# A change to a kernel

A Trainium2 kernel in Tile. Each change is traced through the code before it is run; then its result is given, and at the end why.

## The inputs

From the reference program:

~~~python
D_MODEL = 1024
BATCH = 1
SEQ = 1024
DEPTH = 1
MIX_WIDTH = D_MODEL
HG_WIDTH = MIX_WIDTH // 2
HG_HEAD_DIM = 128
HG_HEADS = HG_WIDTH // HG_HEAD_DIM
GL_WIDTH = MIX_WIDTH - HG_WIDTH
GL_HEADS = 4
GL_DV = GL_WIDTH // GL_HEADS
GL_DK = GL_DV // 2
GL_QK = GL_HEADS * GL_DK
GATE_RANK = 16
GATE_TAU = 16.0
CHUNK = 16
N_GROUPS = 8
EXPERTS_PER_GROUP = 8
N_EXPERTS = N_GROUPS * EXPERTS_PER_GROUP
TOP_K = 2
D_EXPERT = D_MODEL // 2
MOE_BLOCK = 128
DEEPNORM_ALPHA = (2.0 * DEPTH) ** 0.25
DEEPNORM_BETA = (8.0 * DEPTH) ** -0.25
LN_EPS = 1e-5
IN_SPLITS = (HG_WIDTH, HG_WIDTH, HG_WIDTH, HG_WIDTH, GL_QK, GL_QK, GL_WIDTH, GATE_RANK, GL_WIDTH)
IN_COLS = sum(IN_SPLITS)
kernel_name = 'hymba_hgrn2_gla_hmoe_deepnorm'
_drawn_inputs = setup_inputs
def setup_inputs(seed: int = 0) -> dict:
    key = jax.random.key(seed)
    ks = jax.random.split(key, 20)
    L = DEPTH
    f32 = jnp.float32
    def nrm(k, shape, scale):
        return jax.random.normal(k, shape, f32) * scale
    col_scale = jnp.concatenate([jnp.full((n,), DEEPNORM_BETA if i in (2, 6) else 1.0, f32)
                                 for i, n in enumerate(IN_SPLITS)])
    return {
        'x': nrm(ks[0], (BATCH, SEQ, D_MODEL), 1.0),
        'w_in': nrm(ks[1], (L, D_MODEL, IN_COLS), D_MODEL ** -0.5) * col_scale,
        'w_a2': nrm(ks[2], (L, GATE_RANK, GL_QK), GATE_RANK ** -0.5),
        'b_a': nrm(ks[3], (L, GL_QK), 0.1),
        'lb_logits': nrm(ks[4], (L + 1, HG_WIDTH), 0.5),
        'norm_h': 1.0 + nrm(ks[5], (L, HG_WIDTH), 0.02),
        'norm_g': 1.0 + nrm(ks[6], (L, GL_WIDTH), 0.02),
        'w_out': nrm(ks[7], (L, MIX_WIDTH, D_MODEL), MIX_WIDTH ** -0.5 * DEEPNORM_BETA),
        'ln1_g': 1.0 + nrm(ks[8], (L, D_MODEL), 0.02),
        'ln1_b': nrm(ks[9], (L, D_MODEL), 0.02),
        'w_group_router': nrm(ks[10], (L, D_MODEL, N_GROUPS), D_MODEL ** -0.5),
        'w_expert_router': nrm(ks[11], (L, D_MODEL, N_EXPERTS), D_MODEL ** -0.5),
        'w_gate': nrm(ks[12], (L, N_EXPERTS, D_MODEL, D_EXPERT), D_MODEL ** -0.5 * DEEPNORM_BETA),
        'w_up': nrm(ks[13], (L, N_EXPERTS, D_MODEL, D_EXPERT), D_MODEL ** -0.5 * DEEPNORM_BETA),
        'w_down': nrm(ks[14], (L, N_EXPERTS, D_EXPERT, D_MODEL), D_EXPERT ** -0.5 * DEEPNORM_BETA),
        'ln2_g': 1.0 + nrm(ks[15], (L, D_MODEL), 0.02),
        'ln2_b': nrm(ks[16], (L, D_MODEL), 0.02),
    }
def setup_inputs(seed=0):
    import zlib
    import numpy as np
    out = dict(_drawn_inputs(seed))
    spreads = {}
    factors = {'w_a2': 2.684,
     'b_a': 6.441,
     'norm_h': 8.0,
     'norm_g': 8.0,
     'ln1_g': 2.947,
     'ln1_b': 2.803,
     'ln2_g': 2.863,
     'ln2_b': 2.858}
    for name, (base, spread) in spreads.items():
        noise = np.random.default_rng([zlib.crc32(name.encode()), seed]).standard_normal(out[name].shape)
        drawn = base * np.exp(spread * noise) if base else spread * noise
        out[name] = __import__('jax').numpy.asarray(drawn.astype(out[name].dtype))
    for name, factor in factors.items():
        out[name] = (out[name] * factor).astype(out[name].dtype)
    return out
~~~

## The kernel

This version passes the check below. Parts that the changes do not touch are left out, as marked.

~~~python
from contextlib import ExitStack
from types import SimpleNamespace
import numpy as np
import concourse.bass as bass
import concourse.tile as tile
from concourse import mybir
from concourse._compat import with_exitstack
F32 = mybir.dt.float32
F32R = mybir.dt.float32r
BF = mybir.dt.bfloat16
I32 = mybir.dt.int32
AF = mybir.ActivationFunctionType
OP = mybir.AluOpType
AX = mybir.AxisListType
PSUM = bass.MemoryType.PSUM
T = 1024
D = 1024
NT = T // 128
KT = D // 128
NH = 8
NE = 64
FF = 512
CAP = 64
GP = 4
NG = NE // (2 * GP)
# ... lines 26 to 49 left out
def mixer_moe_kernel(ctx: ExitStack, tc: tile.TileContext, x_in, xT_in, wf_in, wv_in, wvg_in, wa2_in,
                     cols_in, wout_in, ln_in, wr_in, wg_in, wu_in, wd_in, const_in, out):
    nc = tc.nc
    npair = NE // 2
    V, S, G, PE = nc.vector, nc.scalar, nc.gpsimd, nc.tensor
# ... lines 55 to 59 left out
    ident = cst[:, C_ID:C_ID + 128]
# ... lines 61 to 68 left out
        V.tensor_scalar(ve, var, EPS, None, op0=OP.add)
        y = pool.tile([128, n], F32, name=nm + "y", **pad)
        t = pool.tile([128, n], F32, name=nm + "t", **pad)
        V.tensor_scalar(t.bitcast(I32), ve.bitcast(I32), 1, None, op0=OP.logical_shift_right)
        V.tensor_scalar(y.bitcast(I32), t.bitcast(I32), -1.0, float(0x5F3759DF), op0=OP.mult, op1=OP.add)
        for _ in range(3):
# ... lines 75 to 78 left out
    def after(a, b, reason, kind=mybir.DependencyClass.Sync):
        tc.add_manual_dep(a.ins, b.ins.name, mybir.DependencyInfo(kind, mybir.DependencyReason.DATA), reason=reason)
    def order(a, b, reason):
        after(a, b, reason, mybir.DependencyClass.NoSync)
# ... lines 83 to 97 left out
    small = gl.enter_context(tc.tile_pool(name="small", bufs=2))
# ... lines 99 to 114 left out
    def weights(i, parts=2):
# ... lines 116 to 230 left out
    def first_blocks():
# ... lines 232 to 236 left out
        def ks(i, parts=2):
            return slice(i * KT // parts, (i + 1) * KT // parts)
        def load_x(E, q, i, parts=2):
            E.dma_start(xr[q][:, ks(i, parts)], xT_in[q][:, ks(i, parts)])
# ... lines 241 to 247 left out
        def upper(q, i, parts, copy):
            return copy(xh[:, ks(i, parts), q * 128:q * 128 + 128], xr[q][:, ks(i, parts)])
        def lower(q, i, parts):
            ts = slice(q * 128, q * 128 + 128)
            return V.tensor_tensor(xl[:, ks(i, parts), ts], xr[q][:, ks(i, parts)], xh[:, ks(i, parts), ts], OP.subtract)
# ... lines 253 to 265 left out
        for i in range(2):
            split_w(0, i)
            for q in range(4):
                up = upper(q, i, 2, S.copy if q < 2 else V.tensor_copy)
                if q == 1 and i == 0:
                    early_x = up
            c = split_w(1, i)
            if i == 0:
                order(c, early_x, "x goes first")
        for i in range(2):
            for q in range(4):
                order(lower(q, i, 2), up, "the upper parts go first")
# ... lines 278 to 280 left out
        banks = [[ps_proj.tile([128, 512], F32, name="pp") for _ in range(2)] for _ in range(2)]
        def products(n, w, k, own, cs=slice(0, 512)):
            hi, lo = wts[w]
            ts = slice(n * 512 + cs.start, n * 512 + cs.stop)
            if own:
                PE.matmul(banks[n][w][:, cs], hi[:, k], xh[:, k, ts], start=(k == 0 and cs.start == 0), stop=False)
                PE.matmul(banks[n][w][:, cs], lo[:, k], xh[:, k, ts], start=False, stop=False)
            else:
                PE.matmul(banks[n][w], hi[:, k], xl[:, k, ts], start=False, stop=(k == KT - 1))
                if k == KT - 1:
                    out_ = queue[w][1](banks[n][w], ts)
                    if n == w == 0:
                        order(out_, cast, "x goes first")
        for c0, c1 in ((0, 128), (128, 256), (256, 512)):
            for k in range(KT)[ks(0)]:
                products(0, 0, k, True, slice(c0, c1))
        for own in (True, False):
            for i in range(2):
                for w in range(own and i == 0, 2):
                    for k in range(KT)[ks(i)]:
                        products(0, w, k, own)
        for w in range(2):
            for own in (True, False):
                for k in range(KT):
                    products(1, w, k, own)
        done[0] = 2
        weights(2)
    def setup():
# ... lines 309 to 327 left out
        for t_ in Ab:
            G.memset(t_, 0.0)
        G.memset(ones, 1.0)
# ... lines 331 to 334 left out
    def prepare(u):
# ... lines 336 to 339 left out
        if u < 4:
            V.tensor_scalar(k, k, oml[:, u:u + 1], lb[:, u:u + 1], op0=OP.mult, op1=OP.add)
            S.activation(lg, k, AF.Ln)
            yield
            V.tensor_scalar(k, k, -1.0, 1.0, op0=OP.mult, op1=OP.add)
        else:
# ... lines 346 to 348 left out
            for n in range(4):
# ... lines 350 to 355 left out
                if n % 2:
                    yield
            S.activation(e, e, AF.Exp, scale=-1.0)
            S.activation(e, e, AF.Ln, bias=1.0)
            G.tensor_tensor(lg, lg, e, OP.subtract)
        yield
        for c in range(NT):
            cs = slice(c * 128, (c + 1) * 128)
            V.tensor_tensor_scan(P[:, cs], ones, lg[:, cs], 0.0, OP.mult, OP.add)
            if c % 2:
                yield
    def second(a, li):
        return a.rearrange("p c (n two h) -> p c n two h", two=2, h=1 << li)[:, :, :, 1] if li else a
    def gla(u):
# ... lines 370 to 372 left out
        rows = [slice(hh * dk, (hh + 1) * dk) for hh in range(nh)]
# ... lines 374 to 415 left out
        def scores(li):
            Kt, Qt = kqs.pop(li)
            if li < 5:
                sp = banks([NT, 16 if li else 32])
                for c in range(NT):
                    for hh in range(nh):
                        for j in range(4):
                            o = c * 128 + 32 * j
                            PE.matmul(sp[hh][32 * j:32 * j + 32, c], Kt[rows[hh], o:o + 32],
                                      second(Qt[rows[hh], None, o:o + 32], li)[:, 0], start=True, stop=True)
                masked(sp, li)
                if li == 4:
                    for hh in range(nh):
                        for j in range(4):
                            d_ = slice(32 * j, 32 * j + 32)
                            (G.tensor_copy if hh == 0 else S.copy)(A[hh][d_, :, d_], acc[d_, hh])
            elif li == 5:
                sp = banks([4, 32])
                for c in range(NT):
                    for hh in range(nh):
                        for b in range(2):
                            o = c * 128 + 64 * b
                            u_ = 64 * b + 32 * (c % 2)
                            PE.matmul(sp[hh][u_:u_ + 32, c // 2], Kt[rows[hh], o:o + 32],
                                      Qt[rows[hh], o + 32:o + 64], start=True, stop=True)
# ... lines 441 to 445 left out
            elif nh == 1:
# ... lines 447 to 453 left out
            else:
                sp = banks([NT, 64])
                for c in range(NT):
                    o = c * 128
                    for hh in range(nh):
                        PE.matmul(sp[hh][rows[hh], c], Kt[rows[hh], o:o + 64], Qt[rows[hh], o + 64:o + 128], start=True,
                                  stop=True)
                for hh in range(nh):
                    S.copy(A[hh][0:64, :, 64:128], sp[hh][rows[hh]])
        def decayed_q():
# ... lines 464 to 466 left out
            order(V.tensor_copy(gdec, QI.rearrange("p (c i) -> p c i", i=128)[:, :, 127]), made[6], "scores go first")
            order(V.tensor_tensor(QI, q, QI, OP.mult), made[6], "scores go first")
        def decayed_k():
# ... lines 470 to 474 left out
            if h0 == 0:
                order(decay, heads[-1], "the next weights go first")
            order(V.tensor_tensor(d, k, d, OP.mult), made[4], "scores go first")
        def turn_k(half):
            tp = bank4()
            for i in range(4):
                c = half * 4 + i
                PE.transpose(tp[:, i], dd["k"][:, c * 128:(c + 1) * 128], ident)
            S.copy(dd["KLt"][:, half * 4:half * 4 + 4], tp)
        def states():
            ups = [bank4() for _ in range(2)]
            for c in range(NT - 1):
                up = ups[c // 4][:, c % 4]
                for hh in range(nh):
                    PE.matmul(up[rows[hh]], dd["KLt"][:, c, rows[hh]], VOA[:, c, h0 + hh], start=True, stop=True)
            for c in range(NT - 1):
                up = ups[c // 4][:, c % 4]
                if c == 0:
                    V.tensor_copy(St[:, c], up)
                else:
                    V.scalar_tensor_tensor(St[:, c], St[:, c - 1], dd["gdec"][:, c:c + 1], up, op0=OP.mult, op1=OP.add)
        osb, ssq = [], []
        def outputs(half):
            if not osb:
                osb.extend(g2.tile([128, NT, 128], F32, name="osb") for _ in range(nh))
                ssq.append(small.tile([128, 2, NT], F32, name="ssq")[:, :nh])
            ops = [bank4() for _ in range(nh)]
            for i in range(4):
                c = 4 * half + i
                for hh in range(nh):
                    if c:
                        PE.matmul(ops[hh][:, i], dd["QI"][rows[hh], c * 128:(c + 1) * 128], St[rows[hh], c - 1],
# ... lines 507 to 511 left out
            for hh in range(nh):
                for i in range(4):
                    junk = small.tile([128, 128], BF, name="junk")
# ... lines 515 to 523 left out
        def turn_o(hh):
            gain = cols[:, 10 + h0 + hh:11 + h0 + hh]
            for half in range(2):
                tp = bank4()
                for i in range(4):
                    PE.transpose(tp[:, i], osb[hh][:, half * 4 + i], ident)
# ... lines 530 to 532 left out
    def mixer():
# ... lines 534 to 538 left out
        for _ in prepare(0):
            pass
# ... lines 541 to 544 left out
        for u in range(6):
# ... lines 546 to 593 left out
            next(steps, None)
            fill(38 if u < 5 else 20)
            turns_due()
            next(steps, None)
            un.outputs(0)
            for _ in steps:
                pass
# ... lines 601 to 616 left out
    tb = ctx.enter_context(tc.tile_pool(name="tables", bufs=1, reuse_waits="tile"))
    rank = tb.tile([128, NT, 2], F32, name="rank")
    gatev = tb.tile([128, NT, 2], F32, name="gatev")
    oh12 = tb.tile([128, 2, NT, NE], BF, name="oh12")
    oh1, oh2 = oh12[:, 0], oh12[:, 1]
    msum = tb.tile([128, NE], F32, name="msum")
    trib = tb.tile([128, 128], BF, name="trib")
    oneb = tb.tile([128, 128], BF, name="oneb")
# ... lines 625 to 629 left out
    gidx = tb.tile([128, 2 * NG], I32, name="gidx")
    rtok = tb.tile([128, 2 * NG], F32, name="rtok")
    sidx = tb.tile([128, 2], I32, name="sidx")
    places = tb.tile([128, NE // 2], F32, name="places")
    place = tb.tile([128, 128], BF, name="place")
# ... lines 635 to 638 left out
    tokf = tb.tile([128, NE // 2], F32, name="tokf")
    gcol = tb.tile([128, NE // 2], F32, name="gcol")
    b1 = ExitStack()
    woh, wol = {}, {}
    def load_wout(k, raws, bufs=None):
        for c in range(0, D, 512):
# ... lines 645 to 650 left out
    w2p = ctx.enter_context(tc.tile_pool(name="w2", bufs=W2N, reuse_waits="tile"))
    for k in range(0, KT, 2):
        wt = w2p.tile([128, 2, 2, D], F32R, name="w2u")
        for j in range(2):
            woh[k + j], wol[k + j] = wt[:, j, 0], wt[:, j, 1]
    ohp = b1.enter_context(tc.tile_pool(name="ohp", bufs=2, reuse_waits="tile"))
    def split(t, half):
# ... lines 658 to 661 left out
        G.tensor_tensor(ol, ot, oh, OP.subtract)
        return oh, ol
    with tc.tile_pool(name="wor", bufs=4, reuse_waits="tile") as wor:
# ... lines 665 to 669 left out
    wst.release()
    xpool.release()
    rp = b1.enter_context(tc.tile_pool(name="rp", bufs=2, reuse_waits="tile"))
    sp2 = b1.enter_context(tc.tile_pool(name="sp2", bufs=2, reuse_waits="tile"))
    wr = rp.tile([128, KT, 72], F32, name="wr", bufs=1)
    S.dma_start(wr, wr_in)
    w1p = ctx.enter_context(tc.tile_pool(name="w1", bufs=W1N, side="right", reuse_waits="tile"))
    preR = tc.alloc_tile_pool(name="preR", bufs=1, side="right", reuse_waits="tile")
    rows = preR.tile([128, 4, 2, 512], F32, name="w3u")
    rt = [rows[:, t] for t in range(4)]
# ... lines 680 to 683 left out
    NU = 6 * npair
    utile = {}
    def load_unit(i):
        if i >= NU:
            return None
        src, e = units[i]
        shape = [128, 4, D] if src is wd_in else [128, KT, FF]
        r = i if i < 4 else (i - 2) % (W1N + W2N)
        pool, name = (preR if i == 4 else preL, "w3u") if i in (4, 5) else (w1p, "w1u") if r < W1N else (w2p, "w2u")
        t = pool.tile(shape, F32, name=name)
        sv = src[e].rearrange("(p c) n -> p c n", c=4 if src is wd_in else KT)
        utile[i] = t
        if i < NU - NSPL:
            return nc.sync.dma_start(t, sv)
        if i % 2 == 0:
            pend.append((t, sv))
            return None
        cuts = (0, 2, 3, 4) if i == NU - 1 else (0, 4, 6, KT) if i == NU - 3 else (0, 2, 4) if src is wd_in else (0, 4, KT)
        for a_, b_ in zip(cuts, cuts[1:]):
            for t_, s_ in (pend[-1], (t, sv)):
                d = nc.sync.dma_start(t_[:, a_:b_], s_[:, a_:b_])
        return d
    def load_after(i):
        if i not in (4, 5):
            load_unit(i + W1N + W2N + (2 if i < 4 else 0))
# ... lines 709 to 711 left out
    ps_h = psB.enter_context(tc.tile_pool(name="ps_h", bufs=4, space=PSUM))
    ps_xt = psB.enter_context(tc.tile_pool(name="ps_xt", bufs=2, space=PSUM))
    ps_l = psB.enter_context(tc.tile_pool(name="ps_l", bufs=1, space=PSUM))
    ps_t = psB.enter_context(tc.tile_pool(name="ps_t", bufs=1, space=PSUM))
    tabp = ps_t.tile([128, NE], F32, name="tabp")
    def router(t):
# ... lines 718 to 733 left out
        m = sp2.tile([128, NE], BF, name="m", bufs=3)
        msb = sp2.tile([128, NE], BF, name="msb", bufs=3)
# ... lines 736 to 739 left out
        order(V.tensor_tensor(fin, ei[:, 1:2], ei[:, 0:1], OP.is_gt), mop, "the ranks' product goes first")
# ... lines 741 to 744 left out
        def gates(behind=None):
# ... lines 746 to 753 left out
            ops.append(V.scalar_tensor_tensor(gd, e2, 1.0, gz, op0=OP.add, op1=OP.mult))
            V.reciprocal(gatev[:, t, 0:1], gd)
            V.tensor_tensor(gatev[:, t, 1:2], gatev[:, t, 0:1], e2, OP.mult)
            ops.append(count())
            if behind:
                for o in ops:
                    order(o, behind, "the rows that are to be fetched go first")
# ... lines 761 to 764 left out
    def ranks(t, E=V):
        m, msb, enc = mt.pop(t)
        R = ps_l.tile([128, NE], F32, name="lp")
        PE.matmul(R, oneb, msb, start=True, stop=False)
        PE.matmul(R, trib, m, start=False, stop=True)
# ... lines 770 to 772 left out
        own = t == NT - 1
        if own:
            E.tensor_tensor(rhs[:, :, :, 0], ov, wide(enc), OP.mult)
        ops = []
        for j, oh in enumerate((oh1, oh2)):
            jk = sp2.tile([128, NE], BF, name="jk")
            ops.append(V.scalar_tensor_tensor(jk, oh[:, t], 1.0, R, op0=OP.mult, op1=OP.mult,
                                              accum_out=rank[:, t, j:j + 1]))
        if not own:
# ... lines 782 to 785 left out
        if not own:
# ... lines 787 to 789 left out
    def table_part(k, dst):
        so, rhs = rst[NT - 1]
        for j in range(2):
            for b in range(2):
                PE.matmul(dst[64 * b:64 * b + 64], so[:, j], rhs[:, j, b, k], start=(k == 1 and j == 0), stop=(j == 1))
# ... lines 795 to 803 left out
    def w_out(t, half, ohl, behind=None):
        oh, ol = ohl
        hpt[t] = [ps_h.tile([128, 512], F32, name="hp") for _ in range(2)]
        for n, hp in enumerate(hpt[t]):
            ns = slice(n * 512, (n + 1) * 512)
            for i in range(4):
# ... lines 810 to 814 left out
                if behind and i == 1 - n:
                    order(end, behind, "the router of the tile before goes first")
# ... lines 817 to 820 left out
    def norm1(t):
# ... lines 822 to 826 left out
        first = t % 2 == 0 and t < NT - 2
        if first:
            mvs[t + 1] = sp2.tile([128, 2, 2], F32, name="mv", bufs=2)
        mv2 = mvs[t + 1] if first else mvs.pop(t) if t < NT - 2 else sp2.tile([128, 1, 2], F32, name="mv1", bufs=2)
        V.bn_aggr(mv2[:, 0 if first else mv2.shape[1] - 1], st.rearrange("p a b -> p (a b)"))
        if first:
# ... lines 833 to 837 left out
        V.tensor_scalar(ve, var, EPS, None, op0=OP.add)
        V.tensor_scalar(g.bitcast(I32), ve.bitcast(I32), 1, None, op0=OP.logical_shift_right)
        V.tensor_scalar(hv, var, EPS, -0.5, op0=OP.add, op1=OP.mult)
        V.tensor_scalar(nrs.bitcast(I32), g.bitcast(I32), -1.0, float(0x5F3759DF - 2 ** 31), op0=OP.mult, op1=OP.add)
        for _ in range(3):
            if n == 1:
                newton.append(V.scalar_tensor_tensor(g, nrs, nrs, hv, op0=OP.mult, op1=OP.mult))
# ... lines 845 to 847 left out
            newton.append(V.scalar_tensor_tensor(nrs, g, 1.5, nrs, op0=OP.add, op1=OP.mult))
# ... lines 849 to 852 left out
    def scaled_rows(t):
        r = rt[t]
        rs, nm, _ = stats[t]
# ... lines 856 to 858 left out
    def logits(t):
        r = rt[t]
        tps = []
        for half in range(2):
            tp = ps_xt.tile([128, 4, 128], F32, name="xtp")
            for i in range(4):
                PE.transpose(tp[:, i], r[:, half, i * 128:(i + 1) * 128], ident)
            tps.append(tp)
        lp = (ps_h.tile([128, 512], F32, name="hp") if t > NT - 3 else ps_l.tile([128, 72], F32, name="lp"))[:, :72]
        for half in range(2):
            xt = rp.tile([128, 4, 128], F32, name="xt", bufs=2)
            S.copy(xt, tps[half])
            for i in range(4):
                c = half * 4 + i
                end = PE.matmul(lp, xt[:, i], wrg[:, c], start=(c == 0), stop=(c == KT - 1))
        rs, nm, _ = stats[t]
# ... lines 875 to 877 left out
        else:
            G.tensor_tensor(lg, csb[:, 0], nm.to_broadcast([128, 72]), OP.mult)
            G.tensor_tensor(lg, lg, csb[:, 1], OP.add)
        V.scalar_tensor_tensor(lg, lp, rs, lg, op0=OP.mult, op1=OP.add)
# ... lines 882 to 884 left out
    xa, xb = [rp.tile([128, 4, 128], F32, name="xt", bufs=2).rearrange("p a b -> p (a b)") for _ in range(2)]
# ... lines 886 to 893 left out
    V.tensor_tensor(wrg, wr, lnc[:, 0, :, None].to_broadcast([128, KT, 72]), OP.mult)
# ... lines 895 to 911 left out
    for i in range(2):
        after(load_unit(i), ld, "the first rows of x go before weights that are needed later")
# ... lines 914 to 933 left out
    for t in range(NT):
        last = t == NT - 1
        second = split(t, 1)
        if last:
# ... lines 938 to 940 left out
        w_out(t, 1, second, behind if last else None)
        norm1(t)
        if t > 1:
            if not last:
                ranks(t - 2)
            tables(t - 2)
        if last:
            logits(t)
        elif t:
# ... lines 950 to 959 left out
    xgs, lns, xts = room[:3], room[3:7], room[7]
    rows_of = {(0, 0): xgs[0], (0, 1): xgs[1], (1, 0): xgs[2]}
    ln1, ln2 = lns[:2], lns[2:]
    gates = router(t)
    for i, o in enumerate(ranks(t - 1, G)):
        order(o, newton[-6 + 2 * i], "between the steps of the last tile's norm")
        order(newton[-5 + 2 * i], o, "between the steps of the last tile's norm")
# ... lines 967 to 971 left out
    V.tensor_tensor(tokf, noff, tabp[:, 0:32], OP.add)
    first = V.tensor_scalar(sidx, tokf[:, 0:2], -1.0, None, op0=OP.add)
    gates(first)
# ... lines 975 to 979 left out
    order(V.tensor_copy(gcol, tabp[:, 32:64]), first, "the rows that are to be fetched go first")
    tabs = V.tensor_tensor(gcol, gcol, gt, OP.add)
    own = tb.tile([128, NE // 2], F32, name="own")
    order(V.tensor_tensor(own, noff, tokf, OP.add), tabs, "the tables go first")
    fin = tb.tile([128, NE // 2], BF, name="fin")
    V.tensor_scalar(fin, own, BIG, None, op0=OP.is_lt)
    infront = tb.tile([128, NE // 2], BF, name="infront")
    quads = lambda a_: a_.rearrange("p (g q) -> p g q", q=GP)
    V.memset(infront, 0.0)
    V.tensor_copy(quads(infront)[:, :, 1], quads(fin)[:, :, 0])
    V.tensor_tensor(quads(infront)[:, :, 2], quads(fin)[:, :, 0], quads(fin)[:, :, 1], OP.add)
    V.tensor_copy(rtok.rearrange("p (g c) -> p g c", c=2)[:, :, 1], quads(own)[:, :, GP - 1])
    V.tensor_scalar(gidx.rearrange("p (g c) -> p g c", c=2)[:, :, 1], quads(own)[:, :, GP - 1], -1.0, None, op0=OP.add)
    b1.close()
    psB.close()
    mp = ExitStack()
    ps_g = mp.enter_context(tc.tile_pool(name="ps_g", bufs=2, space=PSUM))
    ps_c = mp.enter_context(tc.tile_pool(name="ps_c", bufs=4, space=PSUM))
    ps_x = mp.enter_context(tc.tile_pool(name="ps_x", bufs=2, space=PSUM))
    m1 = ctx.enter_context(tc.tile_pool(name="m1", bufs=1, reuse_waits="tile"))
    for xg in (xgs[2], xgs[0]):
        G.memset(xg, 0.0)
    mw = ctx.enter_context(tc.tile_pool(name="mw", bufs=2, reuse_waits="tile"))
    preL = tc.alloc_tile_pool(name="preL", bufs=1, reuse_waits="tile")
    load_unit(8)
    def gather(dst, idx):
        return G.indirect_dma_start(out=dst, out_offset=None, in_=x1d,
                             in_offset=bass.IndirectOffsetOnAxis(ap=idx, axis=0),
                             bounds_check=T - 1, oob_is_err=False)
# ... lines 1009 to 1016 stand in the diff
                products(tp[:, i], half * 4 + i)
            for i in range(4):
# ... lines 1019 to 1027 stand in the diff
                PE.matmul(o, part[:, c], m, start=(i == 0), stop=(i == len(ms) - 1))
        return turned(products, halves)
    def product(gp, up):
        sg = mw.tile([128, FF], F32, name="sg", bufs=1)
        S.activation(sg, gp, AF.Silu)
        V.tensor_tensor(sg, sg, up, OP.mult)
        return sg
    def hidden(sg):
        hp = ps_x.tile([128, 4, 128], F32, name="tp")
        sv = sg.rearrange("p (k c) -> p c k", c=4)
        for c in range(4):
            PE.transpose(hp[:, c], sv[:, c], ident)
        hT = mw.tile([128, 4, 128], F32, name="hT", bufs=1)
        V.tensor_copy(hT, hp)
        return hT
    def scaled(yps, n, gate_col, yh, yl):
        ns = slice(n * 512, (n + 1) * 512)
        S.mul(yh[:, ns], yps[n], gate_col)
        return V.scalar_tensor_tensor(yl[:, ns], yps[n], gate_col, yh[:, ns], op0=OP.mult, op1=OP.subtract)
    def norm2(o, stats_of, w, root=None):
        mv = mw.tile([128, 2], F32, name="mv")
        V.bn_aggr(mv, stats_of.rearrange("p a b -> p (a b)"))
        ve, hv, g, rs = [mw.tile([128, 1], F32, name=n_) for n_ in ("zve", "zhv", "zg", "zy")]
        V.tensor_scalar(ve, mv[:, 1:2], EPS, None, op0=OP.add)
        V.tensor_scalar(hv, mv[:, 1:2], EPS, -0.5, op0=OP.add, op1=OP.mult)
        if root:
            S.activation(g, ve, AF.Sqrt)
            for n in range(2):
                ns = slice(n * 512, (n + 1) * 512)
                V.scalar_tensor_tensor(o[:, ns], root[n], mv[:, 0:1], w[0][:, ns], op0=OP.subtract, op1=OP.mult)
            V.reciprocal(rs, g)
        else:
            V.tensor_scalar(g.bitcast(I32), ve.bitcast(I32), 1, None, op0=OP.logical_shift_right)
            V.tensor_scalar(rs.bitcast(I32), g.bitcast(I32), -1.0, float(0x5F3759DF), op0=OP.mult, op1=OP.add)
        for _ in range(1 if root else 3):
            V.scalar_tensor_tensor(g, rs, rs, hv, op0=OP.mult, op1=OP.mult)
            V.scalar_tensor_tensor(rs, g, 1.5, rs, op0=OP.add, op1=OP.mult)
        if not root:
            V.scalar_tensor_tensor(o, o, mv[:, 0:1], w[0], op0=OP.subtract, op1=OP.mult)
        return V.scalar_tensor_tensor(o, o, rs, w[1], op0=OP.mult, op1=OP.add)
    over = m1.tile([128, 1], I32, name="over")
    onum = m1.tile([128, 1], I32, name="onum")
    def count_check():
        n = NE + NG
        msb = mw.tile([128, n], BF, name="omsb", bufs=1)
        V.tensor_copy(msb[:, 0:NE], msum)
        V.tensor_tensor(msb[:, NE:n], quads(infront)[:, :, 2], quads(fin)[:, :, 2], OP.add)
        cnt = ps_x.tile([128, n], F32, name="tp")
        PE.matmul(cnt, oneb, msb, start=True, stop=True)
        f = mw.tile([128, n], F32, name="omax", bufs=1)
        for a_, b_, most in ((0, NE, CAP), (NE, n, 128)):
            V.tensor_scalar(f[:, a_:b_], cnt[:, a_:b_], float(most), None, op0=OP.is_gt)
        V.tensor_reduce(over, f, AX.X, OP.max)
    one1 = m1.tile([128, 1], F32, name="one1")
    def gained(E, o):
# ... lines 1083 to 1090 stand in the diff
        PE.matmul(tp.rearrange("p a b -> p (a b)"), one1.to_broadcast([128, 128]), w.rearrange("p a b -> p (a b)"),
                  start=True, stop=True)
# ... lines 1093 to 1111 stand in the diff
        col = slice(2 * g, 2 * g + 1)
        V.tensor_scalar(rtok[:, col], tp, 0.0, 2 * BIG, op0=OP.is_le, op1=OP.mult)
        V.tensor_tensor(rtok[:, col], rtok[:, col], tp, OP.add)
        V.tensor_scalar(gidx[:, col], rtok[:, col], -1.0, None, op0=OP.add)
    def classes(p):
        return (0, 1) if p % GP < GP - 1 else (1,)
    def fetch_rows(g, cs=(0, 1)):
        for c in cs:
            gather(rows_of[g % 2, c], gidx[:, 2 * g + c:2 * g + c + 1])
    def split_rows(g, c, E):
        x = rows_of[g % 2, c].rearrange("p (k c) -> p c k", c=KT)
        b0, b1, b2 = [parts[:, c, i] for i in range(3)]
        rest = home.tile([128, KT, 128], F32, name="rest", bufs=1)
        S.copy(b0, x)
        o = E.tensor_tensor(rest, x, b0, OP.subtract)
        if g == 0:
            order(o, evacuated, "the sums of the pair before go first")
        S.copy(b1, rest)
        ends[g] = E.tensor_tensor(b2, rest, b1, OP.subtract)
    def pickers(p):
        g, ms = p // GP, []
        for c in classes(p):
            m = mw.tile([128, 128], BF, name="pick", bufs=4)
            V.tensor_scalar(m, trow[0][:, p % GP], rtok[:, 2 * g + c:2 * g + c + 1], None, op0=OP.is_equal)
            ms += [(parts[:, c, i], m) for i in range(3)]
        return ms
    def adders(p):
        m = ring.tile([128, 2, 128], F32R, name="adds", bufs=1)
        V.tensor_scalar(m, grow[0], tokf[:, p:p + 1], None, op0=OP.is_equal)
        return m
    def add_rows(p, m):
        g, q = divmod(p, GP)
        if q == 0:
            sums[g] = [[ps_c.tile([128, 512], F32, name="cp") for _ in range(2)] for _ in range(2)]
        for c in classes(p):
            for n in range(2):
                for i in range(2):
                    PE.matmul(sums[g][c][n], m[:, c], ys[p][:, i, n * 512:(n + 1) * 512], start=(q == 0 and i == 0),
                              stop=(q == GP - 2 + c and i == 1))
        return finish_rows(g, q - GP + 2) if q > GP - 3 else None
    def finish_rows(g, c):
        xg, cps = rows_of[g % 2, c], sums[g][c]
        st = mw.tile([128, 2, 6], F32, name="st")
        if g == NG - 1 and c:
# ... lines 1156 to 1159 left out
            for n in range(2):
                ns = slice(n * 512, (n + 1) * 512)
                V.scalar_tensor_tensor(xg[:, ns], xg[:, ns], ALPHA, cps[n], op0=OP.mult, op1=OP.add)
                V.bn_stats(st[:, n], xg[:, ns])
            norm2(xg, st, ln2)
        outs.append(scatter(out, gidx[:, 2 * g + c:2 * g + c + 1], xg, T))
        return outs[-1]
    ys, outs, sums, ends, trow, grow = {}, [], {}, {}, [], []
    first = gather(xgs[2], sidx[:, 0:1])
    G.memset(one1, 1.0)
    G.memset(xgs[1], 0.0)
    for i in (5, 9):
        after(load_unit(i), first, "the rows of the first pair go before weights that are needed later")
    def spread(j, pool, name):
        tp = pool.tile([128, 4, 128], F32, name=name)
        for k in range(4):
            PE.matmul(tp[:, k], cols[:, 34 + 4 * j + k:35 + 4 * j + k].to_broadcast([128, 128]), ident, start=True,
                      stop=True)
        o = V.tensor_copy(lns[j // 2].rearrange("p (q c) -> p c q", c=8)[:, 4 * (j % 2):4 * (j % 2) + 4], tp)
        order(o, tabs, "the tables go first")
        return o
    def down(p, yps, hT, n, c):
        for b in range(2):
            PE.matmul(yps[n][64 * b:64 * b + 64], hT[:, c, 64 * b:64 * b + 64],
                      utile[6 * p + 4 + b][:, c, n * 512:(n + 1) * 512], start=(c == 0), stop=(c == 3))
    def pairs():
        nonlocal ring, home, parts, evacuated
# ... lines 1187 to 1209 stand in the diff
                add_rows(p - 1, adds)
                own = [mw.tile([128, 128], F32, name="own") for _ in range(2)]
                V.tensor_scalar(own[0], grow[0][:, 1], tokf[:, p:p + 1], None, op0=OP.is_equal)
                V.tensor_scalar(own[1], ident, ALPHA, None, op0=OP.mult)
# ... lines 1214 to 1279 stand in the diff
                for c in range(4):
                    for n in range(2):
                        down(p, yps, hT, n, c)
                if p < last:
                    for n in range(2):
                        scaled(yps, n, gcol[:, p:p + 1], ys[p][:, 0], ys[p][:, 1])
            if q == 0:
                grow[:] = [row_tokens(g)]
                if g + 1 < NG:
                    first_rows(g + 1)
            if p < last:
                adds = adders(p)
            for b in range(2):
                load_after(6 * p + 4 + b)
            if p == npair // 2:
                count_check()
        y = ring.tile([128, 2, D], F32, name="y")[:, 0]
        S.mul(y[:, 0:512], yps[0], gcol[:, last:last + 1])
        V.tensor_scalar(y[:, 512:D], yps[1], gcol[:, last:last + 1], None, op0=OP.mult)
        for n in range(2):
            PE.matmul(sums[NG - 1][1][n], own[0], y[:, n * 512:(n + 1) * 512], start=False, stop=True)
        finish_rows(NG - 1, 1)
    ring = home = parts = evacuated = None
    with tc.manual_schedule(engines={mybir.EngineType.PE}):
        pairs()
    def block_tables():
        bt = w1p.tile([128, 4096], F32, name="w1u")
# ... lines 1307 to 1312 left out
        msb = mw.tile([128, NE + NG], BF, name="omsb", bufs=1)[:, 0:NE]
        V.tensor_copy(msb, msum)
        cnt = ps_x.tile([128, NE], F32, name="tp")
        PE.matmul(cnt, oneb, msb, start=True, stop=True)
        nb, inc, st_ = t1(NE), t1(NE), t1(NE)
        V.tensor_scalar(nb, cnt, 0.0, None, op0=OP.is_gt)
        for k in range(1, 8):
            V.scalar_tensor_tensor(nb, cnt, float(OVB * k), nb, op0=OP.is_gt, op1=OP.add)
        one = t1(NE)
        V.memset(one, 1.0)
        V.tensor_tensor_scan(inc, one, nb, 0.0, OP.mult, OP.add)
# ... lines 1324 to 1327 left out
        for q in range(NOV // 16):
            cm = xts.rearrange("p (a b) -> p a b", b=NE)
# ... lines 1330 to 1334 left out
        V.tensor_scalar(odd, oexp, 1, 1, op0=OP.logical_shift_right, op1=OP.bitwise_and)
# ... lines 1336 to 1338 left out
        for j, oh in enumerate((oh1, oh2)):
            pr = mw.tile([128, NT, NE], F32, name="sg", bufs=1)
# ... lines 1341 to 1345 left out
        V.tensor_scalar(fl, rk, float(OVB), None, op0=OP.is_ge)
# ... lines 1347 to 1349 left out
        for j, oh in enumerate((oh1, oh2)):
            pr = mw.tile([128, NT, NE], F32, name="sg", bufs=1)
# ... lines 1352 to 1373 left out
    def block(i):
        ei = nc.values_load(oexp[0:1, bass.ds(i, 1)], engines=(mybir.EngineType.SP,), min_val=0, max_val=NE - 1,
                            skip_runtime_bounds_check_because="counts of compares with 63 experts' ends")
        oi = mw.tile([128, 2], I32, name="oi", bufs=1)
        oc = mw.tile([128, 1], F32, name="oc", bufs=1)
# ... lines 1379 to 1381 left out
        xo = xgs[0]
        gather(xo, oi[:, 0:1])
        xt = transposed(xo)
        gp = ps_g.tile([128, FF], F32, name="gu")
        up = ps_g.tile([128, FF], F32, name="gu")
        for src, dst in ((wg_in, gp), (wu_in, up)):
            wt = w2p.tile([128, KT, FF], F32, name="w2u")
            nc.sync.dma_start(wt, src[bass.ds(ei, 1)].rearrange("e (p c) n -> p (e c) n", c=KT))
            for c in range(KT):
                PE.matmul(dst, xt[:, c], wt[:, c], start=(c == 0), stop=(c == KT - 1))
        hT = hidden(product(gp, up))
        wt = w2p.tile([128, 4, D], F32, name="w2u")
        nc.sync.dma_start(wt, wd_in[bass.ds(ei, 1)].rearrange("e (p c) n -> p (e c) n", c=4))
        yo = xgs[1]
        for n in range(2):
            ns = slice(n * 512, (n + 1) * 512)
            yp = ps_g.tile([128, FF], F32, name="gu")
            for c in range(4):
                PE.matmul(yp, hT[:, c], wt[:, c, ns], start=(c == 0), stop=(c == 3))
            S.mul(yo[:, ns], yp, oc)
        scatter(yd, oi[:, 1:2], yo, 2 * T)
    def block_sums():
        for t in range(NT):
            z, y0, y1 = xgs[0], xgs[1], xgs[2]
# ... lines 1406 to 1409 left out
            gained(V, z)
            V.tensor_tensor(y0, y0, y1, OP.add)
            V.scalar_tensor_tensor(z, z, ALPHA, y0, op0=OP.mult, op1=OP.add)
            st = mw.tile([128, 2, 6], F32, name="st")
# ... lines 1414 to 1417 left out
            for o in outs:
                after(d, o, "the general path's rows go over the others")
# ... lines 1420 to 1431 left out
def layout(inp):
    f = np.ascontiguousarray
    x = np.asarray(inp["x"])[0]
    w = np.asarray(inp["w_in"])[0].reshape(KT, 128, 3600).transpose(1, 0, 2)
# ... lines 1436 to 1442 left out
    r = {
        "x": f(x),
        "xT": f(x.reshape(NT, 128, KT, 128).transpose(0, 3, 2, 1)),
# ... lines 1446 to 1455 left out
        "wr": f(np.concatenate([np.asarray(inp["w_group_router"])[0], np.asarray(inp["w_expert_router"])[0]], 1)
                .reshape(KT, 128, 72).transpose(1, 0, 2)),
# ... lines 1458 to 1463 left out
def kernel(**inputs):
# ... lines 1465 to 1469 left out
    for name in _INS:
        a = lay[name]
        arrays[f"in_{name}_dram"] = a
        args.append(nc.dram_tensor(f"in_{name}_dram", a.shape, mybir.dt.from_np(a.dtype), kind="ExternalInput").ap())
    args.append(nc.dram_tensor("out_0_dram", (T, D), F32, kind="ExternalOutput").ap())
# ... lines 1475 to 1477 left out
    return np.asarray(r.results[0]["out_0_dram"]).reshape(1, T, D)
~~~

## The check

Each version is built for the chip and then run in the instruction-level simulator with its race detector on. The run must end, and the outputs must be finite and agree with the reference within bounds. A version can fail by a data race, a semaphore race, a deadlock, NaN or inf, wrong values, a read of memory that it has not written, or a refusal by the build. The simulator fills memory that was never written with NaN and refuses most reads of bytes that still belong to an earlier tile. Tile gives a tile its slot at its first write; tiles of one tag take their slots in the order in which the code first writes them, while other ready work may be reordered; a deadlock over slots is found when the kernel is built. The race detector takes semaphore waits and drains, with what follows from them, as order. Queue order serves between TensorE's matmuls and transposes, except in the row-tile case below; on another engine it does not order a compute instruction's write after an earlier compute instruction's read, whatever the distance. It also counts as data races, when nothing orders them, two engines on one PSUM bank and 32-partition quadrant, reads included; two matmuls from different row tiles of one tiling mode into one bank and quadrant; and two Pool instructions in which different Q7 cores both read or both write the same 16 partitions, the cores being counted from each operand's start partition. A wait on an engine's compute instruction covers its earlier compute instructions. Most reads of SBUF or PSUM bytes last written under another tensor's name are refused, padding included.

## Change 1, to the kernel above

~~~diff
--- before.py
+++ after.py
@@ -1009,8 +1009,8 @@
     def scatter(dst, idx, src, rows):
         return G.indirect_dma_start(out=dst, out_offset=bass.IndirectOffsetOnAxis(ap=idx, axis=0),
                              in_=src, in_offset=None, bounds_check=rows - 1, oob_is_err=False)
-    def turned(products, halves):
-        xt = xts.rearrange("p (c s) -> p c s", c=KT)
+    def turned(products, halves, dst=None):
+        xt = (xts if dst is None else dst).rearrange("p (c s) -> p c s", c=KT)
         for half in halves:
             tp = ps_x.tile([128, 4, 128], F32, name="tp")
             for i in range(4):
@@ -1019,9 +1019,9 @@
                 c = half * 4 + i
                 S.activation(xt[:, c], tp[:, i], AF.Identity, bias=cols[:, 42 + c:43 + c], scale=cols[:, 34 + c:35 + c])
         return xt
-    def transposed(src, halves=(0, 1)):
+    def transposed(src, dst=None):
         sv = src.rearrange("p (k c) -> p c k", c=KT)
-        return turned(lambda o, c: PE.transpose(o, sv[:, c], ident), halves)
+        return turned(lambda o, c: PE.transpose(o, sv[:, c], ident), (0, 1), dst)
     def picked(ms, halves):
         def products(o, c):
             for i, (part, m) in enumerate(ms):
@@ -1083,8 +1083,8 @@
         first = E.tensor_tensor(o, o, ln1[0], OP.mult)
         E.tensor_tensor(o, o, ln1[1], OP.add)
         return first
-    def spread_out(col, n, name, pool):
-        w = mw.tile([128, n, 128], F32, name="sg", bufs=1)
+    def spread_out(col, n, name, pool, w=None):
+        w = mw.tile([128, n, 128], F32, name="sg", bufs=1) if w is None else w.rearrange("p (a b) -> p a b", a=n)
         V.tensor_tensor(w, ident[:, None, :].to_broadcast([128, n, 128]), col[:, :, None].to_broadcast([128, n, 128]),
                         OP.mult)
         tp = ps_x.tile([128, n, 128], F32, name="tp")
@@ -1093,19 +1093,24 @@
         wide = pool.tile([128, n, 128], F32, name=name, bufs=1)
         S.copy(wide, tp)
         return wide
-    def slot_tokens(g):
-        return spread_out(tokf[:, GP * g:GP * g + GP], GP, "trow", mw)
-    def row_tokens(g):
-        return spread_out(rtok[:, 2 * g:2 * g + 2], 2, "grow", ring)
+    def slot_tokens(g, w=None):
+        return spread_out(tokf[:, GP * g:GP * g + GP], GP, "trow", mw, w)
+    def row_tokens(g, w=None):
+        return spread_out(rtok[:, 2 * g:2 * g + 2], 2, "grow", ring, w)
     def count_places():
         tp = ps_x.tile([128, NE // 2], F32, name="tp")
         PE.matmul(tp, oneb, infront, start=True, stop=False)
         PE.matmul(tp, trib, fin, start=False, stop=True)
         V.scalar_tensor_tensor(places, tp, 1.0, fin, op0=OP.add, op1=OP.mult)
     def first_rows(g):
+        for _ in first_rows_of(g):
+            pass
+    def first_rows_of(g):
         tp = ps_x.tile([128, 1], F32, name="tp")
         for q in range(GP - 1):
             col = slice(GP * g + q, GP * g + q + 1)
+            if q == 2:
+                yield
             m = mw.tile([128, 128], F32, name="own")
             V.tensor_scalar(m, place, places[:, col], None, op0=OP.is_equal)
             PE.matmul(tp, m, tokf[:, col], start=(q == 0), stop=(q == GP - 2))
@@ -1187,23 +1192,91 @@
         last = npair - 1
         for j, (pool, name) in enumerate([(ps_g, "gu")] * 2 + [(ps_c, "cp")] * 4):
             spread(j, pool, name)
+        def rows_by(p, u, dst, xt, between={}):
+            for c in range(KT):
+                for b in range(2):
+                    PE.matmul(dst[64 * b:64 * b + 64], xt[:, c, 64 * b:64 * b + 64], utile[6 * p + u + b][:, c],
+                              start=(c == 0), stop=(c == KT - 1))
+                if c in between:
+                    between[c]()
+            for b in range(2):
+                load_after(6 * p + u + b)
+        def gate(p, gp):
+            sg = mw.tile([128, FF], F32, name="sg", bufs=1)
+            return sg, S.activation(sg, gp, AF.Silu)
+        def all_scaled(p, yps):
+            ys[p] = ring.tile([128, 2, D], F32R, name="y")
+            return [scaled(yps, n, gcol[:, p:p + 1], ys[p][:, 0], ys[p][:, 1]) for n in range(2)][-1]
+        def next_rows(g):
+            for c in range(2):
+                order(gained(G, rows_of[g % 2, c]), ends[g], "the next group's rows go first")
+            if g + 1 < NG:
+                fetch_rows(g + 1)
         xt = transposed(xgs[2])
-        for p in range(npair):
+        gather(xgs[0], sidx[:, 1:2])
+        fetch_rows(0, (1,))
+        gp = ps_g.tile([128, FF], F32, name="gu")
+        rows_by(0, 0, gp, xt)
+        sg, _ = gate(0, gp)
+        xt1 = transposed(xgs[0], xgs[2])
+        up = ps_g.tile([128, FF], F32, name="gu")
+        firsts = first_rows_of(0)
+        rows_by(0, 2, up, xt, {2: count_places, 4: lambda: next(firsts), 6: lambda: next(firsts, None)})
+        fetch_rows(0, (0,))
+        V.tensor_tensor(sg, sg, up, OP.mult)
+        gp = ps_g.tile([128, FF], F32, name="gu")
+        hT = []
+        def first_hidden():
+            hT.append(hidden(sg))
+            trow[:] = [slot_tokens(0, xts[:, 0:512])]
+        rows_by(1, 0, gp, xt1, {4: first_hidden})
+        hT = hT[0]
+        sg, _ = gate(1, gp)
+        yps = [ps_c.tile([128, 512], F32, name="cp") for _ in range(2)]
+        for n in range(2):
+            for c in range(4):
+                down(0, yps, hT, n, c)
+        preL.release()
+        preR.release()
+        home = ctx.enter_context(tc.tile_pool(name="home", bufs=1, side="right", reuse_waits="tile"))
+        parts = home.tile([128, 2, 3, KT, 128], BF, name="parts")
+        ring = ctx.enter_context(tc.tile_pool(name="ring", bufs=1, reuse_waits="tile"))
+        rows_of[1, 1] = ring.tile([128, D], F32, name="rows")
+        G.memset(rows_of[1, 1], 0.0)
+        evacuated = all_scaled(0, yps)
+        for c in (1, 0):
+            split_rows(0, c, V)
+        up = ps_g.tile([128, FF], F32, name="gu")
+        rows_by(1, 2, up, xt1, {4: lambda: grow.append(row_tokens(0, xts[:, 512:768]))})
+        V.tensor_tensor(sg, sg, up, OP.mult)
+        for j in (6, 7):
+            spread(j, ps_c, "cp")
+        hT = hidden(sg)
+        first_rows(1)
+        next_rows(0)
+        adds = adders(0)
+        picks = pickers(2)
+        yps = [ps_g.tile([128, 512], F32, name="gu") for _ in range(2)]
+        ys[1] = ring.tile([128, 2, D], F32R, name="y")
+        for n in range(2):
+            for c in range(4):
+                down(1, yps, hT, n, c)
+            if n == 0:
+                add_rows(0, adds)
+                picked(picks, (0,))
+            scaled(yps, n, gcol[:, 1:2], ys[1][:, 0], ys[1][:, 1])
+        xt = picked(picks, (1,))
+        adds = adders(1)
+        for p in range(2):
+            for u in range(4, 6):
+                load_after(6 * p + u)
+        for p in range(2, npair):
             g, q = divmod(p, GP)
-            if p == 0:
-                gather(xgs[0], sidx[:, 1:2])
-                fetch_rows(0, (1,))
-            if p == 1:
-                for c in (1, 0):
-                    split_rows(0, c, V)
             if q == 1:
-                for c in range(2):
-                    order(gained(G, rows_of[g % 2, c]), ends[g], "the next group's rows go first")
-                if g + 1 < NG:
-                    fetch_rows(g + 1)
+                next_rows(g)
             if q > 1 and g + 1 < NG:
                 split_rows(g + 1, q - 2, G)
-            if 0 < p < last:
+            if p < last:
                 picks = pickers(p + 1)
             if p == last:
                 gp = ps_x.tile([128, FF], F32, name="tp")
@@ -1214,66 +1287,32 @@
             else:
                 gp = ps_g.tile([128, FF], F32, name="gu")
             up = ps_g.tile([128, FF], F32, name="gu")
-            for u, dst in ((0, gp), (2, up)):
-                for c in range(KT):
-                    if p == last and u == 2 and c == 0:
-                        for n in range(2):
-                            PE.matmul(sums[g][1][n], own[1], rows_of[g % 2, 1][:, n * 512:(n + 1) * 512], start=False,
-                                      stop=False)
-                    for b in range(2):
-                        PE.matmul(dst[64 * b:64 * b + 64], xt[:, c, 64 * b:64 * b + 64], utile[6 * p + u + b][:, c],
-                                  start=(c == 0), stop=(c == KT - 1))
-                for b in range(2):
-                    load_after(6 * p + u + b)
-                if u == p == 0:
-                    count_places()
-                    first_rows(0)
-                if u == 0:
-                    sg = mw.tile([128, FF], F32, name="sg", bufs=1)
-                    silu = S.activation(sg, gp, AF.Silu)
-                    if p == last:
-                        order(S.activation(mw.tile([128, 1], F32, name="zve"), one1, AF.Sqrt), silu, "one table, then the other")
-                    elif p:
-                        add_rows(p - 1, adds)
-                    if p == last - 1:
-                        order(G.drain(), outs[-1], "the rows that are complete go first")
+            rows_by(p, 0, gp, xt)
+            sg, silu = gate(p, gp)
+            if p == last:
+                order(S.activation(mw.tile([128, 1], F32, name="zve"), one1, AF.Sqrt), silu, "one table, then the other")
+                for n in range(2):
+                    PE.matmul(sums[g][1][n], own[1], rows_of[g % 2, 1][:, n * 512:(n + 1) * 512], start=False, stop=False)
+            else:
+                add_rows(p - 1, adds)
+            if p == last - 1:
+                order(G.drain(), outs[-1], "the rows that are complete go first")
+            rows_by(p, 2, up, xt)
             V.tensor_tensor(sg, sg, up, OP.mult)
-            if p == 0:
-                spread(6, ps_c, "cp")
-                spread(7, ps_c, "cp")
-            if p == 0:
-                transposed(xgs[0], (0,))
-            elif p < last:
+            if p < last:
                 picked(picks, (0,))
             hT = hidden(sg)
-            yps = [ps_g.tile([128, 512], F32, name="gu") if p else ps_c.tile([128, 512], F32, name="cp") for _ in range(2)]
-            if 0 < p < last:
+            yps = [ps_g.tile([128, 512], F32, name="gu") for _ in range(2)]
+            if p < last:
                 ys[p] = ring.tile([128, 2, D], F32R, name="y")
             for n in range(2) if p < last - 1 else ():
                 for c in range(4):
                     down(p, yps, hT, n, c)
                 if n == 0:
-                    if p == 0:
-                        xt = transposed(xgs[0], (1,))
-                        fetch_rows(0, (0,))
-                        trow[:] = [slot_tokens(0)]
-                    else:
-                        xt = picked(picks, (1,))
+                    xt = picked(picks, (1,))
                     if q == 2 and g + 1 < NG:
                         trow[:] = [slot_tokens(g + 1)]
-                if p:
-                    scaled(yps, n, gcol[:, p:p + 1], ys[p][:, 0], ys[p][:, 1])
-            if p == 0:
-                preL.release()
-                preR.release()
-                home = ctx.enter_context(tc.tile_pool(name="home", bufs=1, side="right", reuse_waits="tile"))
-                parts = home.tile([128, 2, 3, KT, 128], BF, name="parts")
-                ring = ctx.enter_context(tc.tile_pool(name="ring", bufs=1, reuse_waits="tile"))
-                rows_of[1, 1] = ring.tile([128, D], F32, name="rows")
-                G.memset(rows_of[1, 1], 0.0)
-                ys[p] = ring.tile([128, 2, D], F32R, name="y")
-                for n in range(2):
-                    evacuated = scaled(yps, n, gcol[:, p:p + 1], ys[p][:, 0], ys[p][:, 1])
+                scaled(yps, n, gcol[:, p:p + 1], ys[p][:, 0], ys[p][:, 1])
             if p > last - 2:
                 if p < last:
                     xt = picked(picks, (1,))
~~~

### Trace

1. Hunks, in the diff's order.
 - `turned`/`transposed`: optional destination; `halves` leaves `transposed`.
 - `spread_out`, `slot_tokens`, `row_tokens`: scratch `w` may be passed instead of the one-slot `mw` tag `sg`.
 - `first_rows` becomes a driver of the generator `first_rows_of`, which yields before `q == 2`.
 - New helpers `rows_by`, `gate`, `all_scaled`, `next_rows`.
 - Pairs 0 and 1 are unrolled, with pair 1's gate rows before pair 0's down rows; `xt1` lives in `xgs[2]`, scratch in `xts`.
 - The loop starts at `p = 2`; its `p == 0` branches go.

2. Python names. `first_hidden` appends to `hT` and reads `sg`. While `rows_by(1, 0, gp, xt1, {4: first_hidden})` runs, `hT` is the list and `sg` is pair 0's tile; `hT = hT[0]` and the next `gate` come after the call. `all_scaled` reads `ring`, assigned before its call. `between={}` is never mutated. The remaining printed call in `block`, `transposed(xo)`, fits the new signature, and `picked` still passes `halves`. This closes.

3. Generator. GP = 4 gives q = 0, 1, 2. At c = 4, `next(firsts)` allocates `tp`, issues q = 0 (start) and q = 1, and stops at the yield. At c = 6, `next(firsts, None)` issues q = 2 (stop) and the `rtok`/`gidx` updates, then ends. `count_places` at c = 2 has written `places`. Between them PE writes only `up`, another bank, so by the Trainium skill's PSUM page no `first_mm` there clears the bits of `tp`. `fetch_rows(0, (0,))` follows and finds `gidx[:, 0]` written.

4. Does `xt1` in `xgs[2]` destroy live data? `xt = transposed(xgs[2])` puts pair 0 into `xts`, and both halves' transposes precede `transposed(xgs[0], xgs[2])` in program order. The Scalar writes to `xgs[2]` wait for transposes of `xgs[0]` issued after rows_by(0, 0), hence after every PE read of `xgs[2]`. All eight 128-column blocks are written before `rows_by(1, 0)`. The next writer is `next_rows(0)`, whose `fetch_rows(1)` gathers to `rows_of[1, 0]`, traced after both `rows_by(1, ...)`. Tile orders these accesses.

5. Rows the gather skips in `xgs[2]` now hold transposed, scaled activations. Is NaN possible? `xgs[0]` was memset before its gather, so every `xt1` value is finite. Pickers match `rtok`, where an empty slot gets `2 * BIG`, so such rows meet zeros and 0 times a finite value is 0. The scatter skips out-of-bounds indices. No value leaks.

6. Is `xts` free as scratch? Its last reader as `xt` is `rows_by(0, 2, up, xt, ...)`. `slot_tokens(0, xts[:, 0:512])` comes at c = 4 of `rows_by(1, 0, gp, xt1)`, which reads `xgs[2]`. 512 = 4 × 128 and 512:768 = 2 × 128 match `n`. Vector writes all of each slice before the PE matmul reads it. `picked(picks, (0,))` and `(1,)` later rewrite the whole of `xts` before `rows_by(2, ...)`. All accesses go under one tile's name.

7. The `sg` tag has one slot. First writes: pair 0's Silu, pair 1's Silu, pair 2's Silu, then `slot_tokens(1)`. Pair 0's `sg` is last read by the transposes in `first_hidden`, at c = 4, before pair 1's gate group ends. `row_tokens(0, ...)` runs while pair 1's `sg` is live, but takes `xts`; with an `sg` tile there it would have stuck. Pair 1's `sg` ends in `hidden(sg)` before pair 2. No cycle.

8. PSUM tags, with PE in program order.
 - `gu`, two slots: two spreads, gp0, up0, gp1 (after Silu 0), up1 (after the product with up0), then `yps` of pair 1 after Silu 1 and product 1. Each evacuation precedes the next PE need.
 - `cp`, four slots: four spreads, two `yps` of pair 0, spreads 6 and 7, then the four sums at `add_rows(0)`. `all_scaled` evacuates the first two and the spreads' copies the rest, before the sums.
 - `tp`, two slots: every tile is evacuated on Vector or Scalar without needing a later PE instruction; `first_rows_of` holds one from c = 4 to c = 6, with no other `tp` written between.
 None blocks.

9. `ring` has one slot per tag. `ys[1] = ring.tile(...)` stands before `add_rows(0, adds)`, which still reads `ys[0]`. Is that a deadlock? The slot is taken at the first write, `scaled(yps, n, ...)` for n = 0, after `add_rows(0, adds)` inside the same trip. So ys[0] is released by PE work that does not need ys[1]. `adds` likewise: `adders(0)`, `add_rows(0)`, `adders(1)`, then `add_rows(1)` in trip 2. `grow` is written once for group 0 before `adders(0)` and again at p = 4.

10. Pools. `preL.release()` and `preR.release()` follow all of `down(0, ...)`, the last readers of units 4 and 5. `home` and `ring` are then allocated as before; tags and sizes do not grow. The first writes to `ys[0]` and the memset of `rows` get tile waits.

11. Weight loads. The real calls remain 0, 1, 2, 3, 6, 7, 8, 9, 10, 11, since 4 and 5 do nothing; the closing loop yields 4, 5, 10, 11. Each sync load waits for its earlier unit's matmuls, now earlier than or at the same place in PE order. No load needed by `rows_by(1, 0)` depends on `down(0)`: units 6 and 7 are not held in `preL`/`preR`.

12. Group rows. `split_rows(0, c, V)` follows `evacuated = all_scaled(0, yps)`, so its order edge has a target. `next_rows(0)` follows both splits, so `ends[0]` exists, and `first_rows(1)` precedes `fetch_rows(1)`. At p = 2, `split_rows(1, 0, G)` reads gathered `xgs[2]`; at p = 3 it reads `ring`'s rows, memset then gathered. `pickers(2)` has `trow`, `rtok` and both classes of `parts`.

13. Middle and last trips. At p = 16 the sequence is rows, `add_rows(15)`, up rows, `picked`, hidden, down, as before. At p = 31 the `own[1]` matmuls move from c = 0 of the second group to just before `rows_by(p, 2, ...)`, which is the same PE position. `G.drain()` at p = 30 stays after `add_rows(29)`. Bank use by `down` and `rows_by` is by 64-column halves with all 128 rows, so no row tiles differ.

14. Weighing. The riskiest new accesses are `xt1` over `xgs[2]` and the scratch in `xts`; `transposed(xgs[0], xgs[2])` after the reads of `xgs[2]`, and `fetch_rows(1)` only inside `next_rows(0)`, close them. The slot orders of `sg`, `y` and `cp` close as well. Unseen sizes (`room`, W1N, W2N) carry some residual doubt. The forecast is a pass.

Verdict before the run: it passes the check (chance of passing: 87 in 100).

### Result

The version passed the check.

## Why change 1 passed

A near version read memory that it had not written, or went out of bounds:

~~~text
RuntimeError: Attempt to read data for sbuf tensor gidx_4796 (id: 373) accessed memory that's potentially conflicting with
  - gahl_101 (line 102, id: 15)
~~~

From that version to this one:

~~~diff
--- before.py
+++ after.py
@@ -1253,6 +1253,6 @@
             spread(j, ps_c, "cp")
         hT = hidden(sg)
+        first_rows(1)
         next_rows(0)
-        first_rows(1)
         adds = adders(0)
         picks = pickers(2)
~~~

The easiest break lies in `gidx`. `next_rows(0)` calls `fetch_rows(1)`, whose class 0 gather reads `gidx[:, 2:3]`. Odd columns are filled beforehand for all groups by the line on `quads(own)[:, :, GP - 1]`, but each even column is written only by `first_rows_of(g)`, which `first_rows(g)` drives, through `V.tensor_scalar(gidx[:, col], rtok[:, col], -1.0, None, op0=OP.add)`. Tile orders a read behind writes traced before it; it cannot supply a write that the code makes later. So `first_rows(1)` must stand before `next_rows(0)`, and here it does.

The near version has the two calls exchanged. Its gather for group 1 then reads column 2 unwritten, and the simulator reports a read of `gidx_4796` meeting bytes of `gahl_101`. The message names no column; the code leaves column 2, since `fetch_rows(1)` reads only columns 2 and 3 and column 3 was written by then. The deciding rule, that most reads of bytes last written under another tensor's name are refused, comes from the check and the message, not from a skill page.

In the kernel before the change, `first_rows(g + 1)` ran at `q == 0`, one trip before `fetch_rows(g + 1)` at `q == 1`; unrolling pairs 0 and 1 turned that distance into one line. The other new risks close too: `xt1` overwrites `xgs[2]` after its last read for pair 0, and scratch in `xts` spares the one-slot `sg` tag.

On a chip. No chip run of this version is shown, and a pass in the simulator leaves that open.

The trace in hindsight. Step 12 decided it, with "`first_rows(1)` precedes `fetch_rows(1)`", the very order whose exchange broke the near version. It did not say that column 2 is the only one of group 1 at stake, and step 14 ranked `xgs[2]` and `xts` as riskier. Step 11 is wrong that every unit's matmuls stand earlier than or at the same place in PE order: those of units 2 and 3, in `rows_by(0, 2, ...)`, now follow the eight transposes of `xgs[0]`, which used to come after them. That slip changes no dependency. The recount agrees: the generator issues two products, then one; the real `load_after` calls are 0 to 3 and 6 to 11; `cp` takes four spreads, two `yps`, two spreads, then four sums. Step 11 rested partly on unprinted `W1N` and `W2N`, and step 14 on the unseen `room`; the run settles those doubts for the simulator.

To carry over. When a loop's first trips are unrolled, check for each gather which call writes the very index column it reads, and that this call is still traced before the gather; columns filled in bulk do not cover the ones filled per group.
